# A change to a kernel

A Trainium2 kernel in raw Bass. Each change is traced through the code before it is run; then its result is given, and at the end why.

## The inputs

From the reference program:

~~~python
D_MODEL = 1024
BATCH = 1
SEQ = 256
DEPTH = 2
CTX_LEN = 256
GRID_W = 64
CHUNK = 64
CONV_W = 5
EPS = 1e-6
SSD_HEAD_DIM = 64
SSD_INNER = D_MODEL
SSD_HEADS = SSD_INNER // SSD_HEAD_DIM
SSD_GROUPS = 2
SSD_STATE = 128
SSD_CONV_DIM = SSD_INNER + 2 * SSD_GROUPS * SSD_STATE
GLA_HEADS = 4
GLA_KEY = D_MODEL // 2
GLA_VAL = D_MODEL
GLA_DK = GLA_KEY // GLA_HEADS
GLA_DV = GLA_VAL // GLA_HEADS
GLA_GATE_RANK = 16
GLA_GATE_NORM = 16.0
GDN_DK = 128
GDN_DV = 128
GDN_QK_HEADS = D_MODEL // GDN_DK
GDN_V_HEADS = 2 * GDN_QK_HEADS
GDN_KEY = GDN_QK_HEADS * GDN_DK
GDN_VAL = GDN_V_HEADS * GDN_DV
GDN_CONV_DIM = 2 * GDN_KEY + GDN_VAL
D_FF = ((8 * D_MODEL + 3 * 256 - 1) // (3 * 256)) * 256
EV_SPLITS = (SSD_INNER, SSD_CONV_DIM, SSD_HEADS, SSD_HEADS,
             GLA_KEY, GLA_KEY, GLA_VAL, GLA_VAL, GLA_GATE_RANK, GLA_GATE_RANK)
EV_IN = sum(EV_SPLITS)
EV_OUT = SSD_INNER + GLA_VAL
OD_IN = sum(OD_SPLITS)
OD_OUT = GDN_VAL
~~~

The reference program's inputs, by name, type and shape:

~~~text
x: float32 [1, 256, 1024]
c: float32 [1, 1024]
ctx: float32 [1, 256, 1024]
c_ctx: float32 [1024]
mod_w: float32 [2, 1024, 6144]
mod_b: float32 [2, 6144]
norm_mix: float32 [2, 1024]
norm_ffn: float32 [2, 1024]
ffn_w1: float32 [2, 1024, 2816]
ffn_w3: float32 [2, 1024, 2816]
ffn_w2: float32 [2, 2816, 1024]
ev_w_in: float32 [1, 1024, 5696]
ssd_conv_w: float32 [1, 5, 1536]
ssd_conv_b: float32 [1, 1536]
ssd_dt_bias: float32 [1, 2, 16]
ssd_a_log: float32 [1, 2, 16]
ssd_d: float32 [1, 16]
ssd_norm: float32 [1, 1024]
gla_gate_w: float32 [1, 2, 16, 512]
gla_gate_b: float32 [1, 2, 512]
gla_norm: float32 [1, 256]
ev_w_out: float32 [1, 2048, 1024]
od_w_in: float32 [1, 1024, 6208]
gdn_conv_w: float32 [1, 5, 4096]
gdn_dt_bias: float32 [1, 2, 16]
gdn_a_log: float32 [1, 2, 16]
gdn_norm: float32 [1, 128]
od_w_out: float32 [1, 2048, 1024]
final_norm: float32 [1024]
~~~

## The kernel

This version passes the check below. Parts that the changes do not touch are left out, as marked.

~~~python
from contextlib import ExitStack
import numpy as np
import concourse.bass as bass
from concourse import mybir
P = 128
F32 = mybir.dt.float32
ALU = mybir.AluOpType
ACT = mybir.ActivationFunctionType
AX_X = mybir.AxisListType.X
D = 1024
KC = D // P
CTX = 256
LAT = 256
T = CTX + LAT
TT = T // P
# ... lines 16 to 54 left out
NROW = 144
# ... lines 56 to 94 left out
def gdn_masks():
# ... lines 96 to 102 left out
    for ty in range(2):
        for h in range(2):
            d = h ^ ty
            rows = slice(64 * h, 64 * h + 64)
# ... lines 107 to 181 left out
def pack_weights(w):
# ... lines 183 to 188 left out
    def wide(mat, c0, n, kcs=(KC,)):
# ... lines 190 to 251 left out
def backbone(nc, x_in, w_in, cols_in, rows_in, gate_in, const_in, out):
    plan = make_plan()
    ctx = ExitStack()
    with ctx:
# ... lines 256 to 265 left out
        rows = sb("rows", [1, NROW])
        mod = sb("mod", [P, 2, 48, 2])
        gain = sb("gain", [P, 2, 2, KC, 2])
        wide = sb("wide", [P, 3, T])
        small = sb("small", [P, 1024])
        gl_tmp = sb("gl_tmp", [P, T])
# ... lines 272 to 274 left out
        ws = sb("ws", [P, 9216])
        arena = sb("arena", [P, 20480])
        extra = sb("extra", [P, 3072])
        psum = ctx.enter_context(nc.psum_tensor("psum", [P, 8, 512], F32))
# ... lines 279 to 284 left out
        def area(where, start, *dims):
            n = int(np.prod(dims))
            a = where[:, start:start + n]
            assert start + n <= where.shape[1], (start, dims)
            names = "abcd"[:len(dims)]
            if len(dims) == 1:
                return a
            kw = {names[i]: dims[i] for i in range(len(dims) - 1)}
            return a.rearrange(f"p ({' '.join(names)}) -> p {' '.join(names)}", **kw)
# ... lines 294 to 360 left out
        b_lane = area(small, 896, 4, 32)
        g_state = area(ws, 0, 2, V_H, P)
        g_inv = (area(ws, 4096, 32, 64), area(ws, 6144, 32, 64))
        g_r = (area(ws, 8192, 4, P), area(extra, 2560, 4, P))
        g_vn = area(ws, 8704, 4, P)
# ... lines 366 to 371 left out
        homes = ((ws[:, 0:2048], ws[:, 2048:4096], ws[:, 6144:8192]),
                 (extra[:, 0:2048], ws[:, 2048:4096], ws[:, 0:2048]),
                 (ring[:, 0, :], ring[:, 1, :], ring[:, 2, :]),
                 (extra[:, 0:2048], ring[:, 1, :], ring[:, 2, :]))
        def u_flat(b):
            return homes[b][0]
# ... lines 378 to 388 stand in the diff
            return rs_k[:, i * T:(i + 1) * T] if i < 8 else rs_q[:, (i - 8) * LAT:(i - 7) * LAT]
        def l2_src(i):
            return k1[:, i] if i < 8 else q1[:, i - 8]
# ... lines 392 to 397 stand in the diff
            return d, k, h, TILE_AT[d][k]
        def tiles_done(p):
# ... lines 400 to 408 left out
        def product_bank(n):
            return (item_banks(n)[1], n % 4 // 2 * 256) if n < 8 else (item_banks(n)[1], 0)
# ... lines 411 to 417 stand in the diff
            if i < 8:
                return 2 + i // 4, i % 4
# ... lines 420 to 430 left out
        MOD1_COPIED = {MOD1_SLOTS[m]: MOD1_EARLY + m // 2 for m in range(1, len(MOD1_SLOTS), 2)}
        MOD1_TAKEN = {i + 1: q for i, q in MOD1_COPIED.items()}
# ... lines 433 to 439 stand in the diff
            return ty, ab, 2 * s + ab, ty * 4 + 2 * s + ab
        def batch(b):
# ... lines 442 to 474 left out
        S = {n: sem(n) for n in """
            ab_ln ab_raw beta c_ready decay dt_ln dt_raw edge edge_sums eps_set final_ready gk
            gk_ln gk_raw gl_ready gla_att gla_exp gla_far gla_kdec gla_lv gla_masked gla_near gla_out
            gla_qk gla_scores gla_taken gla_zeroed h_ready hidden k_copied k_tok k_tok1 k_tr k_tr1 l2_ln l2_mul l2_rs
            l2_sq l2_sum merged mix_rs mix_transposed mixed banks_zeroed mod_columns mod_copied mod_rows mod_taken mod1_used rows_copied rows_spread rs scaled
            square square_used ssd_bc ssd_diag ssd_dt ssd_exp ssd_masked ssd_p ssd_pair ssd_r ssd_seg ssd_summed ssd_x ssd_y
            dt_copied dt_turned late_rows late_copied late_columns late_taken summed neg_eg beta_lanes inv_zeroed z_done z_taken z_ready
            """.split()}
        conv_sems = {stage: {n: sem(f"{n}_{stage}") for n in "conv padded silu tr tr_taken".split()}
                     for stage in ("xbc", "qkv")}
        s_masks = sem("gdn_masks_loaded")
# ... lines 486 to 492 stand in the diff
        def drained(eng, b):
            eng.wait_ge(s_drained[b % 4], b // 4 + 1)
        def in_order(eng, steps):
            counts = {}
            def own(ins, s):
                counts[id(s)] = counts.get(id(s), 0) + 1
                eng.wait_ge(s, counts[id(s)])
            def link(ins):
                own(ins.then_inc(steps, 1), steps)
# ... lines 502 to 516 left out
        def seg(s):
# ... lines 518 to 525 left out
        def _(sp):
# ... lines 527 to 529 left out
            sp.dma_start(rows[:, :], rows_in).then_inc(s_in, 16)
            sp.dma_start(const[:, 0:6, :], consts[:, 0:6, :]).then_inc(s_in, 16)
            sp.dma_start(const[:, NCONST - 1:NCONST, :], consts[:, NCONST - 1:NCONST, :]).then_inc(s_in, 16)
            for n, (ncol, kc, release) in enumerate(plan.blocks):
# ... lines 534 to 540 left out
                if n == out1:
# ... lines 542 to 548 left out
                    sp.wait_ge(G["inv"], 4)
# ... lines 550 to 552 left out
                if n >= FIRST + RING:
# ... lines 554 to 556 left out
                    else:
                        sp.wait_ge({"done": s_done, "used": s_used, "rows": S["late_rows"], "z": S["z_done"]}[kind], value)
# ... lines 559 to 563 left out
        def _(pe):
# ... lines 565 to 711 left out
                if q > 0:
                    pe.wait_ge(S["mod_taken"], q)
                mod_products(plan.stages["mod1"][q][0], 7).then_inc(S["mod_rows"], 1)
# ... lines 715 to 721 stand in the diff
                w = mod1_home[:, m % 2, :].rearrange("p (c n) -> p c n", c=KC // 2)
                for c in range(KC // 2):
                    last = mm(psum[32 * c:32 * c + 2, BQ, :], csilu[:, half * KC // 2 + c, :], w[:, c, :],
# ... lines 725 to 736 left out
            def norm_sum(tag, c):
                lo = NORMS[tag][2] * CTX
                pe.wait_ge(S["square"], NORM_AT[tag][0] * KC + c + 1)
                mm(psum[:, 5, lo:T], ones, wide[:, c % 2, lo:T], start=(c == 0), stop=(c == KC - 1)).then_inc(S["square_used"], 1)
            def gemm_and_norm(stage, src, total, tag, meanwhile=None):
                for g in range(D // CB):
                    gemm(stage, g, src, total, lo=NORMS[tag][2] * CTX, meanwhile=meanwhile if g == 0 else None)
# ... lines 744 to 750 left out
            def conv_stage(stage):
                C = conv_sems[stage]
                info = CONVS[stage]
                for g in range(info["tiles"] // 2):
                    src = lambda c, s=span(stage, 2 * g): hT[:, c, s]
# ... lines 756 to 771 left out
            def transpose_conv(stage, t):
# ... lines 773 to 777 left out
                src = dest if dest is not None else conv_out[:, n % 2]
# ... lines 779 to 1024 left out
            def l2_sums(p):
                for i in (2 * p, 2 * p + 1):
# ... lines 1027 to 1029 left out
                    mm(psum[:, 4 + i % 2, l2_span(i)], ones, wide[:, i % 2, l2_span(i)]).then_inc(S["l2_sum"], 1)
            def key_rows(h):
                if h < 2:
                    pe.wait_ge(G["mul"], 8)
# ... lines 1034 to 1045 left out
            def gdn():
                def item(b, nl):
# ... lines 1048 to 1051 left out
                    dec = wide[:, n % 2, :].rearrange("p (u y) -> p u y", y=64)
                    if n == 0:
                        pe.wait_ge(S["l2_ln"], 16)
                        pe.wait_ge(S["l2_mul"], 8)
                        pe.wait_ge(conv_sems["qkv"]["tr_taken"], 16)
                    elif n == 20:
                        pe.wait_ge(G["inv"], 3)
                    if n > 8:
                        pe.wait_ge(G["exp"], n)
                    elif 2 <= n < 8:
                        pe.wait_ge(G["exp"], n - 1)
                    pe.wait_ge(G["dec"], n + 1)
# ... lines 1064 to 1071 left out
                    last.then_inc(G["seg"], 1)
# ... lines 1073 to 1075 left out
                    if n > 8:
                        pe.wait_ge(G["mul"], n)
                    elif n >= 2:
                        pe.wait_ge(G["mul"], n - 1)
# ... lines 1080 to 1091 left out
                                last = mm(psum[halves(h), PB, 64 * q:64 * q + 64], k1[:, hq, at:at + 64], q1[:, hq, at - CTX:at - CTX + 64])
                    last.then_inc(G["kk"], 1)
                def off_diagonal_first(b, halves_of=(0, 1)):
# ... lines 1095 to 1107 stand in the diff
                    base_r = bases(b)[0]
                    for hf in halves_of:
                        pe.wait_ge(G["z_copied"], 2 * b + hf + 1)
                        for u in range(16):
# ... lines 1112 to 1118 stand in the diff
                                else:
                                    last = mm(psum[rows, half_bank(b, hf), cols_], ru, zu)
                        last.then_inc(G["off"], 1)
                def solve(i):
                    c, g = i // 4, i % 4
                    ty, ab, j, e = chunk(c)
                    if g == 0 and c % 2 == 0:
                        pe.wait_ge(G["inv"], c // 2 + 1)
# ... lines 1127 to 1134 left out
                    for v in range(4):
                        for h in range(2):
                            rows = halves(h)
                            o, y = psum[rows, BX, v * P:(v + 1) * P], g_inv[ty][rows, 16 * ab + 4 * g + v, :]
# ... lines 1139 to 1158 left out
                def query_reads(i):
                    c, g = i // 4, i % 4
                    ty, ab, j, e = chunk(c)
                    if i == 16:
                        pe.wait_ge(S["l2_mul"], 16)
# ... lines 1164 to 1186 left out
                def outputs(i):
# ... lines 1188 to 1190 left out
                    pe.wait_ge(G["mask"], 4 if c < 6 else 8)
# ... lines 1192 to 1195 left out
                    for v in range(4):
                        for h in range(2):
                            rows = halves(h)
                            last = mm(psum[rows, BO, v * P:(v + 1) * P], att_unit(c // 2, 16 * ab + 4 * g + v)[rows], g_vn[rows, v, :])
# ... lines 1200 to 1211 left out
                        off_diagonal_first(0)
                off_diagonal_second(0)
                pe.wait_ge(S["k_tok1"], QK_H)
# ... lines 1215 to 1223 stand in the diff
                        reads(i + 1)
                    elif SUMMED < i < 30:
# ... lines 1226 to 1230 left out
                    if i in OFF_SECOND:
                        off_diagonal_second(OFF_SECOND[i], (0,))
                    if i in MOD1_TAKEN:
                        mod1_columns(MOD1_TAKEN[i])
                    for m in range(len(MOD1_SLOTS)):
                        if MOD1_SLOTS[m] == i:
# ... lines 1237 to 1242 stand in the diff
                        off_diagonal_second(OFF_SECOND[i], (1,))
                    if 15 <= i < 31:
# ... lines 1245 to 1249 left out
            mm(psum[:, 7, 0:NROW], ones[0:1, :], rows[0:1, :]).then_inc(S["rows_spread"], 1)
# ... lines 1251 to 1292 left out
        def _(act):
            link, own = in_order(act, steps["act"])
            def f(o, i, func, **kw):
                return nc.scalar.activation(o, i, func, **kw)
            def load_tables(n):
                nc.scalar.add_instruction(mybir.InstLoadActFuncSet(name=nc.get_next_instruction_name(), ins=[], outs=[], act_func_set_id=n))
            def mod_copy(q):
                b = out_of("mod0", q)
                act.wait_ge(s_done, b + 1)
                f(mod_row[:, q * 512:(q + 1) * 512], psum[:, b % 4, :], ACT.Copy).then_inc(s_drained[b % 4], 1)
                act.wait_ge(s_drained[b % 4], b // 4 + 1)
            def late_copy(q):
# ... lines 1305 to 1307 left out
                own(f(late_row, psum[:, 4, :], ACT.Copy).then_inc(S["late_copied"], 1), S["late_copied"])
            def mod1_copy(q, bank):
# ... lines 1310 to 1312 left out
                own(f(mod_piece, psum[:, bank, :], ACT.Copy).then_inc(S["mod_copied"], 1), S["mod_copied"])
            def norm(tag):
# ... lines 1315 to 1321 left out
                for c in range(KC):
# ... lines 1323 to 1326 left out
                    own(f(wide[:, c % 2, lo:T], xT[:, c, lo:T], ACT.Square).then_inc(S["square"], 1), S["square"])
# ... lines 1328 to 1331 left out
                own(f(wide[:, 2, lo:T], wide[:, 2, lo:T], ACT.Exp, scale=-0.5).then_inc(S["rs"], 1), S["rs"])
# ... lines 1333 to 1341 left out
            def conv_stage(stage):
# ... lines 1343 to 1360 left out
                for t in range(n_tiles):
# ... lines 1362 to 1368 left out
                    f(raw[:, t % 2, s0:s1, PAD:PAD + CTX], psum[:, b % 4, s0 * CTX:T].rearrange("p (s t) -> p s t", t=CTX), ACT.Copy).then_inc(s_drained[b % 4], 1)
# ... lines 1370 to 1389 left out
            def z_copy(fill):
                act.wait_ge(S["z_done"], fill + 1)
                g, f_ = fill // 2, fill % 2
                own(f(z0[:, 2 * f_:2 * f_ + 2, g * CB:(g + 1) * CB], psum[:, 2 + fill % 2, :].rearrange("p (a b) -> p a b", a=2),
                      ACT.Copy).then_inc(S["z_taken"], 1), S["z_taken"])
# ... lines 1395 to 1425 left out
            def mixed(tag, n_tiles, at, scale, dest, width):
                for t in range(n_tiles):
                    act.wait_ge(S["mix_transposed"], MIX_AT[tag][0] + t + 1)
                    own(f(dest[:, at + t, :], psum[:, 6 + t % 2, 0:width], ACT.Copy, scale=scale(t)).then_inc(S["mixed"], 1), S["mixed"])
            def keys_and_queries():
                for t in range(8):
# ... lines 1432 to 1435 left out
                    f(q0[:, :, t] if t < 4 else k0[:, :, t - 4], psum[:, b % 4, :].rearrange("p (a b) -> p a b", b=P),
                      ACT.Copy, scale=GLA_DK ** -0.5 if t < 4 else 1.0).then_inc(s_drained[b % 4], 1)
                    act.wait_ge(s_drained[b % 4], b // 4 + 1)
            def gla():
# ... lines 1440 to 1476 left out
                def far_copy(p):
# ... lines 1478 to 1481 left out
                    own(f(att0[:, n % 2].rearrange("p a b -> p (a b)"), psum[:, 1, 256 * (j % 2):256 * (j % 2) + 256], ACT.Copy).then_inc(S["gla_far"], 1), S["gla_far"])
# ... lines 1483 to 1529 left out
            def l2_squares(p):
                for i in (2 * p, 2 * p + 1):
                    if i - 1 > 0:
                        act.wait_ge(S["l2_sum"], i - 1)
                    own(f(wide[:, i % 2, l2_span(i)], l2_src(i), ACT.Square).then_inc(S["l2_sq"], 1), S["l2_sq"])
            def l2_scales(first):
# ... lines 1536 to 1540 left out
                own(f(r, r, ACT.Exp, scale=-0.5, bias=eps_col[:, 1:2] if first else 0.0).then_inc(S["l2_rs"], 1), S["l2_rs"])
# ... lines 1542 to 1548 left out
            def gdn():
                def item(b, nl):
                    n, t = item_no(b, nl), nl % 4
                    PA = item_banks(n)[0]
                    act.wait_ge(G["seg"], n + 1)
# ... lines 1554 to 1557 left out
                    else:
                        ins = f(att_ctx[:, 8 * t:8 * t + 8, :], psum[:, PA, :].rearrange("p (a b) -> p a b", b=64), ACT.Exp)
                    own(ins.then_inc(G["exp"], 1), G["exp"])
# ... lines 1561 to 1574 stand in the diff
                    s, ty, e0 = batch(b)
                    y = g_inv[ty]
                    for hf in range(2):
                        act.wait_ge(G["off"], 2 * b + hf + 1)
                        for h in range(2):
                            d = h ^ ty
                            rows = slice(64 * h + 32 * d, 64 * h + 32 * d + 32)
                            at = 32 * (1 - d)
                            ins = f(y[rows, 16 * hf:16 * hf + 16, at:at + 32],
                                    psum[rows, half_bank(b, hf), :].rearrange("p (u c) -> p u c", c=32), ACT.Copy, scale=-1.0)
                    own(ins.then_inc(G["inv"], 1), G["inv"])
                def key_rows(h):
                    act.wait_ge(S["k_tr1"], h + 1)
                    own(f(k_tok1[:, :, h * P:(h + 1) * P], psum[:, 6 + h % 2, :].rearrange("p (a b) -> p a b", a=TT),
                          ACT.Copy).then_inc(S["k_tok1"], 1), S["k_tok1"])
# ... lines 1590 to 1631 left out
                def squares(c, g):
                    act.wait_ge(G["o_taken"], 4 * (c - 4) + g + 1)
                    ab = chunk(c)[1]
                    for v in range(4 * g, 4 * g + 4):
                        link(f(wide[:, 0, 0:P], o1[:, ab, v * P:(v + 1) * P], ACT.Square,
# ... lines 1637 to 1640 left out
                act.wait_ge(S["l2_mul"], 8)
# ... lines 1642 to 1648 left out
                gate(1)
                for g in range(2, 6):
                    gate(g)
# ... lines 1652 to 1670 stand in the diff
                        read_scaled(i + 1)
                    if slot_item(i):
# ... lines 1673 to 1678 stand in the diff
                    if i in OFF_SECOND:
                        inverse(OFF_SECOND[i], 1)
                    if i in OFF_TAKEN:
                        inverse_off(OFF_TAKEN[i])
# ... lines 1683 to 1700 left out
            for i in range(2):
# ... lines 1702 to 1705 left out
                f(dtT[:, half], psum[32:64, b % 4, 0:CTX], ACT.Copy).then_inc(s_drained[b % 4], 1)
                act.wait_ge(s_drained[b % 4], b // 4 + 1)
            own(f(stat[:, 0:1], stat[:, 0:1], ACT.Copy).then_inc(S["gl_ready"], 1), S["gl_ready"])
            own(f(stat[:, 1:2], stat[:, 1:2], ACT.Copy).then_inc(S["dt_copied"], 1), S["dt_copied"])
# ... lines 1710 to 1727 left out
        def _(dve):
            link, own = in_order(dve, steps["dve"])
            V = nc.vector
            def tt(o, a, b, op):
                return V.tensor_tensor(o, a, b, op)
# ... lines 1733 to 1738 left out
            def bc(a, axis, n):
                sh = list(a.shape)
                sh.insert(axis, n)
                return a.unsqueeze(axis).to_broadcast(sh)
# ... lines 1743 to 1751 left out
            def late_taken(q):
                at = 4 * (MOD_FIRST + q)
                dve.wait_ge(S["late_columns"], q + 1)
                own(tt(mod[:, 0, at:at + 4], psum[:, 5, 0:8].rearrange("p (a b) -> p a b", b=2),
                       bc(cl("mod_b", at, 4), 2, 2), ALU.add).then_inc(S["late_taken"], 1), S["late_taken"])
            def mod1_taken(q):
                dve.wait_ge(S["mod_columns"], q + 2)
                own(tt(mod[:, 1, 4 * q:4 * q + 4], psum[:, 7, 0:8].rearrange("p (a b) -> p a b", b=2),
                       bc(cl("mod_b", 48 + 4 * q, 4), 2, 2), ALU.add).then_inc(S["mod_taken"], 1), S["mod_taken"])
            def norm(tag):
                i, which, s_lo = NORMS[tag]
                dve.wait_ge(S["rs"], NORM_AT[tag][0] + 1)
                for c in range(KC):
                    for s in range(s_lo, 2):
                        x, r, h = xT[:, c, seg(s)], wide[:, 2, seg(s)], hT[:, c, seg(s)]
                        if tag == "fin":
                            own(stt(x, x, cl("final", c), r, ALU.mult, ALU.mult).then_inc(S["final_ready"], 1), S["final_ready"])
# ... lines 1769 to 1772 left out
                        own(stt(h, x, gain[:, i, which, c, s:s + 1], r, ALU.mult, ALU.mult).then_inc(S["scaled"], 1), S["scaled"])
            def l2_scaled(tiles):
                dve.wait_ge(S["l2_rs"], 1)
                for i in tiles:
                    a = l2_src(i)
                    own(tt(a, a, l2_rs(i), ALU.mult).then_inc(S["l2_mul"], 1), S["l2_mul"])
            def l2_taken(p):
                for i in (2 * p, 2 * p + 1):
                    dve.wait_ge(S["l2_sum"], i + 1)
                    own(copy(l2_rs(i), psum[:, 4 + i % 2, l2_span(i)]).then_inc(S["l2_ln"], 1), S["l2_ln"])
            def conv_stage(stage):
                C = conv_sems[stage]
                info = CONVS[stage]
                def evac(t):
# ... lines 1787 to 1790 left out
                    src = psum[:, 6 + n % 2, :].rearrange("p (a b) -> p a b", a=TT)
# ... lines 1792 to 1795 left out
                    own(copy(dest, src).then_inc(C["tr_taken"], 1), C["tr_taken"])
                own(V.memset(ws[:, 0:1040], 0.0).then_inc(C["padded"], 1), C["padded"])
                for t in range(info["tiles"]):
# ... lines 1799 to 1824 left out
                    if stage == "qkv" and t == 6:
                        dve.wait_ge(S["edge"], 2)
                        own(ts(neg_eg, eg, -1.0, None, ALU.mult).then_inc(S["neg_eg"], 1), S["neg_eg"])
# ... lines 1828 to 1834 left out
            def ssd():
# ... lines 1836 to 1841 left out
                for g in range(SSD_G):
                    for d in DIRS:
                        own(tt(g_mask[:, d, g], psum[:, g, :].rearrange("p (a b) -> p a b", a=TT), bc(upto_incl[d], 1, TT), ALU.mult).then_inc(S["ssd_masked"], 1), S["ssd_masked"])
# ... lines 1845 to 1848 left out
                def inputs(m):
                    d, k = m // 3, m % 3
                    j = TILE_AT[d][k]
                    own(tt(xw[m % 2], per_head(x0[:, j]), bc(edge[:, j, d * 16:d * 16 + 16], 2, SSD_P), ALU.mult).then_inc(S["ssd_x"], 1), S["ssd_x"])
                def scores(w):
# ... lines 1854 to 1861 left out
                    own(tt(p_seg[:, w % 2], e_seg[:, w % 2], g_dt[:, w % 2], ALU.mult).then_inc(S["ssd_p"], 1), S["ssd_p"])
                def add_diag(q):
# ... lines 1864 to 1866 left out
                    own(tt(y, y, psum[:, 6 + q % 2, :], ALU.add).then_inc(S["ssd_summed"], 1), S["ssd_summed"])
                def accumulate(v):
# ... lines 1869 to 1877 left out
                    if k == 3:
                        own(tt(y, y, ytmp, ALU.add).then_inc(S["ssd_y"], 1), S["ssd_y"])
# ... lines 1880 to 1883 left out
                    own(tt(st0[:, g], st0[:, g], psum[:, 0, :], ALU.add).then_inc(S["ssd_y"], 1), S["ssd_y"])
# ... lines 1885 to 1898 left out
                own(tt(y0, y0, z0, ALU.mult).then_inc(S["summed"], 1), S["summed"])
# ... lines 1900 to 1902 left out
                for t in range(8):
                    y = y0[:, :, t * P:(t + 1) * P]
                    own(tt(y, y, bc(group_rs[:, :, t // 4], 2, P), ALU.mult).then_inc(S["merged"], 1), S["merged"])
            def gate_taken(j):
                dve.wait_ge(S["gk_ln"], j + 1)
                own(stt(gk[:, j], psum[:, 4:6, :], 0.0, gtmp.rearrange("p (a b) -> p a b", a=2), ALU.min, ALU.subtract).then_inc(S["gk"], 1), S["gk"])
            def gla():
# ... lines 1910 to 1918 left out
                def weigh(p):
# ... lines 1920 to 1924 left out
                    for b in range(LEV):
                        n = 1 << b
                        o = e[:, b].rearrange("p h (k u i) -> p (h k) u i", u=2, i=n)
                        src = bass.AP(low.tensor, low.offset, [low.ap[0], [2 * n, P // n], [to_high + n, 2], [1, n]])
# ... lines 1929 to 1950 left out
                def attention(p):
# ... lines 1952 to 1954 left out
                    own(tt(near[:, :, 0:NEAR * 32], psum[:, 0, 0:2 * NEAR * 32].rearrange("p (h c) -> p h c", h=2),
                           bc(near_mask[d], 1, 2), ALU.mult).then_inc(S["gla_masked"], 1), S["gla_masked"])
                    if k % 2 == 0:
                        V.tensor_reduce(near[:, :, NEAR * 32:], near[:, :, 0:NEAR * 32].rearrange("p h (l c) -> p h c l", c=32), AX_X, ALU.add)
                    else:
                        if n > 0:
                            dve.wait_ge(S["gla_att"], n)
                        own(V.tensor_reduce(near_sum, near.rearrange("p h (l c) -> p h c l", c=32), AX_X, ALU.add).then_inc(S["gla_near"], 1), S["gla_near"])
                    if k < 3:
                        kd = kdec0[:, p % 3]
                        dve.wait_ge(S["gla_exp"], LEVEL_UNITS * (p + 1))
                        own(tt(kd, kd, k_tok0[:, j, h0 * P:(h0 + 2) * P], ALU.mult).then_inc(S["gla_kdec"], 1), S["gla_kdec"])
# ... lines 1967 to 1969 left out
                own(V.memset(psum[:, 1, :], 0.0).then_inc(S["gla_zeroed"], 1), S["gla_zeroed"])
# ... lines 1971 to 2007 left out
            def ffn(i):
                lo = i * CTX
                for g in range(D_FF // CB):
                    for ff in range(2):
# ... lines 2012 to 2015 left out
                        tt(hidden[:, t, lo:T], gate_act[:, t % 4, lo:T], psum[:, b % 4, lo:T], ALU.mult).then_inc(s_drained[b % 4], 1)
                        dve.wait_ge(s_drained[b % 4], b // 4 + 1)
                        own(ts(stat[:, 31:32], stat[:, 31:32], 0.0, None, ALU.mult).then_inc(S["hidden"], 1), S["hidden"])
                residual(f"dn{i}", i, 1)
            def gdn():
                def item(b, nl):
                    n, t = item_no(b, nl), nl % 4
                    PB, first = product_bank(n)
                    dve.wait_ge(G["exp"], n + 1)
                    dve.wait_ge(G["kk"], products_of(n))
                    if nl < 4:
                        u = u_flat(b)[:, 512 * t:512 * t + 512].rearrange("p (x v c) -> p x v c", v=2, c=32)
                        ins = tt(u, u, bc(psum[:, PB, first:first + 256].rearrange("p (x c) -> p x c", c=32), 2, 2), ALU.mult)
                    else:
                        for i in range(2):
                            a = att_half(b, t, i).rearrange("p (h v c) -> p h v c", v=2, c=64)
                            ins = tt(a, a, bc(psum[:, PB, 128 * i:128 * i + 128].rearrange("p (h c) -> p h c", c=64), 2, 2), ALU.mult)
                    own(ins.then_inc(G["mul"], 1), G["mul"])
                def to_lanes(b):
# ... lines 2035 to 2041 stand in the diff
                    for k in ks:
                        w = 32 - k
                        tmp = lane_tmp[:, 0:k * w].rearrange("p (r c) -> p r c", c=w)
                        link(tt(tmp, bc(lane_m[:, k, 0:k], 2, w), bc(lane_r[:, k, k:32], 1, k), ALU.mult))
                        link(tt(lane_r[:, 0:k, k:32], lane_r[:, 0:k, k:32], tmp, ALU.subtract))
                def from_lanes(b):
# ... lines 2048 to 2064 stand in the diff
                            stt(st, st, g_last[:, 1 ^ ty, e, v:v + 1], psum[:, BS[1], v % 4 * P:(v % 4 + 1) * P], ALU.mult, ALU.add)
                        dve.wait_ge(G["s_scaled"], i - 3)
                    for d in DIRS:
# ... lines 2068 to 2070 left out
                        elif d == 0:
                            ins = tt(st, st, psum[:, BS[d], :], ALU.add)
                    own(ins.then_inc(G["s"], 1), G["s"])
                def add_values(i):
# ... lines 2075 to 2078 left out
                    for v in range(4):
                        at = (4 * g + v) * P
                        ins = stt(g_r[i % 2][:, v], psum[:, BR, v * P:(v + 1) * P], neg_eg[:, e, 4 * g + v:4 * g + v + 1],
                                  v1[:, j, at:at + P], ALU.mult, ALU.add)
# ... lines 2083 to 2090 left out
                def collect_reads(i):
# ... lines 2092 to 2094 left out
                    for v in range(4):
                        at = (4 * g + v) * P
                        o = o1[:, ab, at:at + P]
                        ins = stt(o, psum[:, BQ, v * P:(v + 1) * P], eg[:, e, 4 * g + v:4 * g + v + 1], o, ALU.mult, ALU.add)
                    own(ins.then_inc(G["q_taken"], 1), G["q_taken"])
                def collect(i):
# ... lines 2101 to 2106 left out
                    own(tt(o, o, psum[:, BO, :], ALU.add).then_inc(G["o_taken"], 1), G["o_taken"])
                for nl in range(4):
                    item(0, nl)
                to_lanes(0)
# ... lines 2111 to 2120 stand in the diff
                        add_values(i + 1)
                    if i >= 24:
                        collect_reads(i)
                    if i in TO_LANES:
                        to_lanes(TO_LANES[i])
                    eliminate(*slot_steps(i))
# ... lines 2127 to 2143 left out
            own(V.memset(psum[:, 0:5, :], 0.0).then_inc(S["banks_zeroed"], 1), S["banks_zeroed"])
            link(V.memset(eps_col[:, 0:1], EPS))
            own(V.memset(eps_col[:, 1:2], float(np.log(GDN_DK ** -0.5))).then_inc(S["eps_set"], 1), S["eps_set"])
# ... lines 2147 to 2155 left out
            own(tt(dt, psum[:, 7, 0:128].rearrange("p (a b) -> p a b", a=TT), bc(row_bc[:, 0:32], 1, TT), ALU.add).then_inc(S["dt_raw"], 1), S["dt_raw"])
            dve.wait_ge(S["dt_ln"], 1)
            link(stt(dt, dt, 0.0, tmp128, ALU.max, ALU.add))
            own(stt(da, dt, -1.0, bc(a_exp[:, 0:32], 1, TT), ALU.mult, ALU.mult).then_inc(S["decay"], 1), S["decay"])
# ... lines 2160 to 2168 left out
            for ty in range(2):
                for h in range(2):
                    d, rows = h ^ ty, halves(h)
# ... lines 2172 to 2179 left out
            for ty in range(2):
                for h in range(2):
                    d, rows = h ^ ty, halves(h)
# ... lines 2183 to 2186 left out
            own(V.transpose(b_lane.rearrange("p a b -> p (a b)"), beta.rearrange("p a b -> p (a b)")).then_inc(S["beta_lanes"], 1), S["beta_lanes"])
# ... lines 2188 to 2194 left out
        def _(pool):
            link, own = in_order(pool, steps["pool"])
            G_ = nc.gpsimd
            def tt(o, a, b):
                return G_.tensor_tensor(o, a, b, ALU.mult)
            def bc(a, axis, n):
                sh = list(a.shape)
                sh.insert(axis, n)
                return a.unsqueeze(axis).to_broadcast(sh)
            pool.wait_ge(S["decay"], 1)
            pool.wait_ge(conv_sems["xbc"]["tr_taken"], 10)
            for u in range(32):
                w, d = u // 2, u % 2
                at = d * 16 + w % 4 * 4
                if u > 1:
                    pool.wait_ge(S["ssd_seg"], u - 1)
                own(tt(g_decay[:, d], bc(da[:, w // 4, at:at + 4], 2, P), bc(upto_incl[d], 1, 4)).then_inc(S["ssd_r"], 1), S["ssd_r"])
# ... lines 2212 to 2218 stand in the diff
                    link(G_.memset(lane_r_flat(b), 0.0))
                    own(G_.tensor_copy(lane_r_flat(b)[:, 0:1024:33], b_lane[:, 2 * ty + s]).then_inc(G["r_init"], 1), G["r_init"])
                def item(b, nl):
# ... lines 2222 to 2233 stand in the diff
                    pool.wait_ge(G["mul"], n + 1)
                    for i in range(2):
                        a = att_half(b, t, i).rearrange("p (u c) -> p u c", c=64)
                        ins = tt(a, a, bc(g_upto[ty], 1, 4))
                    own(ins.then_inc(G["mask"], 1), G["mask"])
# ... lines 2239 to 2241 left out
                lanes_init(0)
                item(0, 2)
# ... lines 2244 to 2263 stand in the diff
                        mask(*slot_item(i))
            pool.wait_ge(S["beta_lanes"], 1)
# ... lines 2266 to 2269 left out
def kernel(**inputs):
# ... lines 2271 to 2274 left out
    arrays = {"x": xT, "w": pack_weights(w), "cols": pack_columns(w), "rows": pack_rows(w),
# ... lines 2276 to 2284 left out
~~~

## The check

Each version is built for the chip and then run in the instruction-level simulator with its race detector on. The run must end, and the outputs must be finite and agree with the reference within bounds. A version can fail by a data race, a semaphore race, a deadlock, NaN or inf, wrong values, a read of memory that it has not written, or a refusal by the build. The simulator fills memory that was never written with NaN and refuses most reads of bytes that still belong to an earlier tile. The race detector takes semaphore waits and drains, with what follows from them, as order. Queue order serves between TensorE's matmuls and transposes, except in the row-tile case below; on another engine it does not order a compute instruction's write after an earlier compute instruction's read, whatever the distance. It also counts as data races, when nothing orders them, two engines on one PSUM bank and 32-partition quadrant, reads included; two matmuls from different row tiles of one tiling mode into one bank and quadrant; and two Pool instructions in which different Q7 cores both read or both write the same 16 partitions, the cores being counted from each operand's start partition. A wait on an engine's compute instruction covers its earlier compute instructions. Most reads of SBUF or PSUM bytes last written under another tensor's name are refused, padding included.

## Change 1, to the kernel above

~~~diff
--- before.py
+++ after.py
@@ -378,11 +378,19 @@
         def u_part(b):
             return u_flat(b).rearrange("p (a x u c) -> p a x u c", a=4, x=2, u=8)
         def lanes(b):
+            if b == 1:
+                return area(ws, 8192, 32, 32), area(extra, 2048, 32, 32)
             return area(homes[b][1], 0, 32, 32), area(homes[b][1], 1024, 32, 32)
         def lane_r_flat(b):
-            return homes[b][1][:, 1024:2048]
+            return extra[:, 2048:3072] if b == 1 else homes[b][1][:, 1024:2048]
         def bases(b):
+            if b == 1:
+                return area(ws, 8192, 32, 32), u_part(1)[:, :, 0]
             return area(homes[b][2], 0, 32, 32), area(homes[b][2], 1024, 32, 32)
+        def turned(b, m):
+            return bases(b)[1][:, m // 8, m % 8] if b == 1 else bases(b)[1][:, m]
+        def z_home(b, hf):
+            return extra[:, 2560:3072] if (b, hf) == (1, 1) else wide[:, 2 if b == 1 else 1 + hf, :]
         rs_k = arena[:, 16384:20480]
         rs_q = ws[:, 4096:6144]
         def l2_rs(i):
@@ -392,6 +400,7 @@
         def l2_span(i):
             return slice(0 if i < 8 else CTX, T)
         lane_tmp = gl_tmp[:, 0:256]
+        pool_tmp = gl_tmp[:, 256:512]
         att_ctx = v1[:, 0:2, :].rearrange("p a b -> p (a b)").rearrange("p (m l) -> p m l", l=64)
         def pair_at(p):
             d, k, h = p % 2, p // 2 % 4, p // 8 * 2
@@ -411,7 +420,7 @@
         def products_of(n):
             return min(n + 1, 4) if n < 8 else n - 3
         def half_bank(b, hf):
-            return ((4, 5), (7, 3), (0, 1), (0, 1))[b][hf]
+            return ((4, 5), (7, 2), (0, 1), (0, 1))[b][hf]
         def item_no(b, nl):
             return 4 * b + nl if nl < 4 else 12 + 4 * (b - 2) + nl
         def slot_item(i):
@@ -433,7 +442,7 @@
         assert len(MOD1_TAKEN) == len(MOD1_SLOTS) // 2
         OFF_FIRST = {12: 2, 20: 3}
         OFF_SECOND = {13: 2, 21: 3}
-        OFF_TAKEN = {0: 1, 14: 2, 22: 3}
+        OFF_TAKEN = {14: 2, 22: 3}
         def chunk(c):
             s, cc = c // 4, c % 4
             ty, ab = cc // 2, (0, 1, 1, 0)[cc]
@@ -486,7 +495,7 @@
         s_x = sem("stream_loaded")
         s_levels = sem("level_masks_loaded")
         G = {n: sem(f"gdn_{n}") for n in """
-            dec seg exp kk mul mask r_init r_out z z_copied off inv diag
+            dec seg exp kk mul mask r_init laned eliminated r_out z z_copied off inv diag
             ks r v_added x vs_taken vn_taken sd s s_scaled q q_scaled q_taken o o_taken
             """.split()}
         block = ctx.enter_context(nc.Block())
@@ -715,7 +724,7 @@
             def mod1_half(m):
                 q, half = MOD1_EARLY + m // 2, m % 2
                 if m == 0:
-                    pe.wait_ge(G["inv"], 2)
+                    pe.wait_ge(G["inv"], 1)
                 if half == 0:
                     pe.wait_ge(S["mod_copied"], q)
                 pe.wait_ge(s_mod1[m % 2], 16 * (m // 2 + 1))
@@ -1095,13 +1104,12 @@
                     pe.wait_ge(G["r_out"], b + 1)
                     if b >= 2:
                         pe.wait_ge(G["mul"], item_no(b, 7) + 1)
-                    base_t = bases(b)[1]
                     for hf in halves_of:
                         for u in range(16):
                             m = 16 * hf + u
                             for p in (0, 64):
                                 last = mm(psum[p + 32:p + 64, half_bank(b, hf), 32 * u:32 * u + 32],
-                                          u_part(b)[p:p + 32, m // 8, 1, m % 8], base_t[p:p + 32, m])
+                                          u_part(b)[p:p + 32, m // 8, 1, m % 8], turned(b, m)[p:p + 32])
                         last.then_inc(G["z"], 1)
                 def off_diagonal_second(b, halves_of=(0, 1)):
                     s, ty, e0 = batch(b)
@@ -1112,7 +1120,7 @@
                             m = 16 * hf + u
                             for h in range(2):
                                 rows = slice(64 * h + 32, 64 * h + 64)
-                                zu, ru = wide[rows, 1 + hf, 32 * u:32 * u + 32], base_r[rows, m]
+                                zu, ru = z_home(b, hf)[rows, 32 * u:32 * u + 32], base_r[rows, m]
                                 cols_ = slice(32 * u, 32 * u + 32)
                                 if h ^ ty == 0:
                                     last = mm(psum[64 * h:64 * h + 32, half_bank(b, hf), cols_], zu, ru)
@@ -1215,9 +1223,10 @@
                 for g in range(4, 8):
                     drained(pe, out_of("z1", g))
                 off_diagonal_first(1)
-                off_diagonal_second(1)
                 for i in range(32):
                     solve(i)
+                    if i == 3:
+                        pe.wait_ge(G["inv"], 2)
                     if i > 16:
                         outputs(i - 1)
                     if 3 <= i <= SUMMED:
@@ -1237,6 +1246,8 @@
                             mod1_half(m)
                     if i < 28:
                         state_steps(i)
+                    if i == 0:
+                        off_diagonal_second(1)
                     if i in OFF_FIRST:
                         off_diagonal_first(OFF_FIRST[i], (1,))
                     if i in OFF_SECOND:
@@ -1561,14 +1572,17 @@
                 def z_copies(b):
                     for hf in range(2):
                         act.wait_ge(G["z"], 2 * b + hf + 1)
-                        own(f(wide[:, 1 + hf, :], psum[:, half_bank(b, hf), :], ACT.Copy).then_inc(G["z_copied"], 1), G["z_copied"])
+                        own(f(z_home(b, hf), psum[:, half_bank(b, hf), :], ACT.Copy).then_inc(G["z_copied"], 1), G["z_copied"])
                 def inverse(b, h):
                     s, ty, e0 = batch(b)
                     y = g_inv[ty]
                     src = bases(b)[h ^ ty]
                     for i in range(2):
                         rows = slice(64 * h + 32 * i, 64 * h + 32 * i + 32)
-                        ins = f(y[rows, :, 32 * i:32 * i + 32], src[rows], ACT.Copy)
+                        to = y[rows, :, 32 * i:32 * i + 32]
+                        if b == 1 and h ^ ty == 1:
+                            to = to.rearrange("p (a u) c -> p a u c", a=4)
+                        ins = f(to, src[rows], ACT.Copy)
                     if h == 1:
                         own(ins.then_inc(G["diag"], 1), G["diag"])
                 def inverse_off(b):
@@ -1652,19 +1666,14 @@
                     key_rows(2 * g - 4)
                     key_rows(2 * g - 3)
                 gate(6)
-                act.wait_ge(S["inv_zeroed"], 1)
                 act.wait_ge(G["r_out"], 1)
                 z_copies(0)
+                act.wait_ge(S["inv_zeroed"], 1)
                 inverse(0, 0)
                 inverse(0, 1)
                 gate(7)
+                inverse_off(0)
                 load_tables(LOG_EXP)
-                inverse_off(0)
-                act.wait_ge(S["inv_zeroed"], 2)
-                act.wait_ge(G["r_out"], 2)
-                z_copies(1)
-                inverse(1, 0)
-                inverse(1, 1)
                 for i in range(32):
                     take(i)
                     if 3 <= i < SUMMED - 1:
@@ -1673,6 +1682,15 @@
                         item(*slot_item(i))
                     if 4 <= i < 28:
                         scale_state(i)
+                    if i == 0:
+                        z_copies(1)
+                    if i == 1:
+                        act.wait_ge(S["inv_zeroed"], 2)
+                        act.wait_ge(G["r_out"], 2)
+                        inverse(1, 0)
+                    if i == 2:
+                        inverse(1, 1)
+                        inverse_off(1)
                     if i in OFF_FIRST:
                         z_copies(OFF_FIRST[i])
                         inverse(OFF_FIRST[i], 0)
@@ -2035,7 +2053,11 @@
                     s, ty, e0 = batch(b)
                     lane_m = lanes(b)[0]
                     link(V.transpose(lane_m.rearrange("p c r -> p (c r)"), u_part(b)[:, :, 0].rearrange("p a u c -> p c a u")))
-                    link(tt(lane_m, lane_m, bc(b_lane[:, 2 * ty + s], 1, 32), ALU.mult))
+                    ins = tt(lane_m, lane_m, bc(b_lane[:, 2 * ty + s], 1, 32), ALU.mult)
+                    if b == 1:
+                        own(ins.then_inc(G["laned"], 1), G["laned"])
+                        return
+                    link(ins)
                     dve.wait_ge(G["r_init"], b + 1)
                 def eliminate(b, ks):
                     lane_m, lane_r = lanes(b)
@@ -2048,17 +2070,18 @@
                     lane_r = lanes(b)[1]
                     base_r, base_t = bases(b)
                     if b == 1:
-                        dve.wait_ge(G["z"], 2)
+                        dve.wait_ge(G["eliminated"], 1)
                     elif b == 3:
                         dve.wait_ge(G["inv"], 3)
-                    V.transpose(base_t.rearrange("p m r -> p r m"), lane_r)
+                    if b == 1:
+                        V.transpose(base_t.rearrange("p a u r -> p r a u"), lane_r)
+                    else:
+                        V.transpose(base_t.rearrange("p m r -> p r m"), lane_r)
                     own(V.transpose(base_r.rearrange("p m c -> p c m"), lane_r.rearrange("p r c -> p c r")).then_inc(G["r_out"], 1), G["r_out"])
                 def update(i):
                     c, g = i // 4, i % 4
                     ty, ab, j, e = chunk(c)
                     dve.wait_ge(G["sd"], i + 1)
-                    if i == 0:
-                        dve.wait_ge(G["diag"], 2)
                     if c > 0:
                         for v in range(4 * g, 4 * g + 4):
                             st = g_state[:, 1, v]
@@ -2111,10 +2134,12 @@
                 eliminate(0, range(31, 24, -1))
                 for nl in range(4):
                     item(1, nl)
+                to_lanes(1)
                 eliminate(0, range(24, 0, -1))
                 from_lanes(0)
-                to_lanes(1)
-                eliminate(1, range(31, 0, -1))
+                dve.wait_ge(S["l2_rs"], 2)
+                l2_scaled(range(8, 16))
+                own(V.memset(g_inv[0].rearrange("p a b -> p (a b)"), 0.0).then_inc(S["inv_zeroed"], 1), S["inv_zeroed"])
                 from_lanes(1)
                 for i in range(32):
                     if SUMMED - 1 <= i < 31:
@@ -2212,7 +2237,7 @@
             def gdn():
                 def lanes_init(b):
                     s, ty, e0 = batch(b)
-                    if b > 0:
+                    if b > 1:
                         pool.wait_ge(G["r_out"], b)
                     if b == 2:
                         pool.wait_ge(s_done, out_of("z1", 7) + 1)
@@ -2222,12 +2247,23 @@
                     s, ty, e0 = batch(b)
                     n, t = item_no(b, nl), nl % 4
                     if n in (8, 20):
-                        pool.wait_ge(G["off"], 4 if n == 8 else 6)
+                        pool.wait_ge(G["off"], 2 if n == 8 else 6)
                     if n >= 2:
                         pool.wait_ge(G["seg"], n - 1)
                     v = 8 * (t % 2)
                     own(tt(wide[:, n % 2, :].rearrange("p (u y) -> p u y", y=64), bc(das[:, e0 + t // 2, v:v + 8], 2, 64),
                            bc((g_span if nl < 4 else g_upto)[ty], 1, 8)).then_inc(G["dec"], 1), G["dec"])
+                def eliminate(b):
+                    lane_m, lane_r = lanes(b)
+                    for k in range(31, 0, -1):
+                        w = 32 - k
+                        tmp = pool_tmp[:, 0:k * w].rearrange("p (r c) -> p r c", c=w)
+                        link(tt(tmp, bc(lane_m[:, k, 0:k], 2, w), bc(lane_r[:, k, k:32], 1, k)))
+                        ins = G_.tensor_tensor(lane_r[:, 0:k, k:32], lane_r[:, 0:k, k:32], tmp, ALU.subtract)
+                        if k > 1:
+                            link(ins)
+                        else:
+                            own(ins.then_inc(G["eliminated"], 1), G["eliminated"])
                 def mask(b, nl):
                     s, ty, e0 = batch(b)
                     n, t = item_no(b, nl), nl % 4
@@ -2244,20 +2280,17 @@
                 item(0, 3)
                 for nl in range(4):
                     item(1, nl)
-                pool.wait_ge(S["l2_mul"], 8)
-                pool.wait_ge(S["l2_rs"], 2)
-                for i in range(8, 16):
-                    a = l2_src(i)
-                    tt(a, a, l2_rs(i)).then_inc(S["l2_mul"], 1)
-                pool.wait_ge(S["l2_mul"], 16)
-                own(G_.memset(g_inv[0].rearrange("p a b -> p (a b)"), 0.0).then_inc(S["inv_zeroed"], 1), S["inv_zeroed"])
                 lanes_init(1)
-                pool.wait_ge(G["inv"], 1)
-                own(G_.memset(g_inv[1].rearrange("p a b -> p (a b)"), 0.0).then_inc(S["inv_zeroed"], 1), S["inv_zeroed"])
-                lanes_init(2)
+                pool.wait_ge(G["laned"], 1)
+                eliminate(1)
                 for i in range(32):
                     if slot_item(i):
                         item(*slot_item(i))
+                    if i == 0:
+                        pool.wait_ge(G["inv"], 1)
+                        G_.memset(g_inv[1].rearrange("p a b -> p (a b)"), 0.0).then_inc(S["inv_zeroed"], 1)
+                        pool.wait_ge(S["inv_zeroed"], 2)
+                        lanes_init(2)
                     if i in TO_LANES and i > 4:
                         lanes_init(TO_LANES[i])
                     if slot_item(i) and slot_item(i)[1] >= 4:
~~~

### Trace

**Step 1. The hunks.**
- Batch 1 homes: `lanes(1)` = ws 8192:9216 and extra 2048:3072. `bases(1)` = ws 8192:9216 and the x=0 blocks of `u_part(1)` in extra 0:2048. New `turned` and `z_home`.
- `pool_tmp` = gl_tmp 256:512.
- `half_bank(1)`: (7,3) to (7,2).
- `OFF_TAKEN` loses slot 0. New semaphores `laned`, `eliminated`.
- PE: `mod1_half` waits inv 1, `turned` and `z_home` are used, `off_diagonal_second(1)` moves to the end of i=0, inv 2 is awaited after `solve(3)`.
- ACT: batch 1 work moves into i=0, 1, 2, and `inverse_off(0)` precedes the table load.
- DVE: `to_lanes(1)` moves up and signals `laned`. DVE takes the q scaling and the g_inv[0] memset, and its batch 1 elimination and its diag wait go.
- Pool: `eliminate(1)` is new, the g_inv[1] memset and `lanes_init(2)` move to i=0, and item 8 waits off 2.

**Step 2. Do the batch 1 lane buffers have an order?** DVE writes lane_m (ws 8192:9216) with a linked transpose, then multiplies and increments `laned`. Pool runs `lanes_init(1)` on extra 2048:3072 with `link` and `own`, then waits `laned` 1. Each Pool product and subtract is linked, and the last (k=1) increments `eliminated`. DVE's `from_lanes(1)` waits `eliminated` 1 before writing base_r over lane_m and base_t over u x=0. The earlier transpose that read u x=0 is linked. DVE no longer needs `r_init` 2, since it only reads lane_r after Pool is done.

**Step 3. Does `eliminate` on Pool compute the same?** First trip k=31: w=1, tmp 31 elements. Middle k=16: 16·16 = 256, exactly `pool_tmp`. Last k=1: w=31, tmp 31. The local `tt` multiplies, and the subtract is written as `G_.tensor_tensor(..., ALU.subtract)`. All operands are in SBUF and float32, legal for Pool. Every access starts at partition 0, so each core keeps its own 16 partitions. DVE's `lane_tmp` is gl_tmp 0:256, disjoint. Other users of gl_tmp 256:512 at that time are not printed.

**Step 4. Shapes.** `base_t.rearrange("p a u r -> p r a u")` has three free dims (32,4,8), as the input of `to_lanes` has. Output block r has its 32 lanes in order a·8+u, and `turned(1, m)` reads `[:, m//8, m%8]`. m=0 gives (0,0), m=17 gives (2,1), m=31 gives (3,7). The off-diagonal x=1 blocks stay intact for `off_diagonal_first(1)`. In `inverse`, `h ^ ty == 1` selects `bases(1)[1]`, four-dimensional, and `to` is split with a=4 to match.

**Step 5. z_home.** For (1,0) it is wide[:,2], for (1,1) extra 2560:3072, 512 elements each. The latter overlays lane_r(1). `z_copies(1)` waits z 4 for that half; the PE reached it after `r_out` 2, which DVE signals after both transposes read lane_r. wide[:,2] was read by `off_diagonal_second(0)`, and ACT passed off 2 in `inverse_off(0)` first.

**Step 6. Item 8's shorter wait.** Pool writes wide[:,0] for n=8 and wide[:,1] for n=9. Batch 0's z in wide[:,1] is read before off 2. Batch 1's z no longer touches wide[:,1]. Off 2 suffices.

**Step 7. Overlays with `g_r` and `g_vn`.** `g_r[0]` is ws 8192:8704 and `g_vn` ws 8704:9216, together base_r(1). `g_r[1]` is z_home(1,1). ACT's `read_scaled(i + 1)` starts at i=3, so `g_r[0]` is first written for 4, after `inverse_off(1)` at i=2 waited off 4 and ACT waited its own inv. The diag own-wait covers ACT's reads of base_r. For `g_vn`, `outputs` first runs for 16, but the writer in `take` is left out. If it wrote at i=0 it would strike base_r; the printed consumers only need it from 16.

**Step 8. Removed diag wait.** `update(0)` writes g_state, ws 0:4096. Batch 1 no longer lives there. Batch 0's u (ws 0:2048) is read by the PE before `sd` 1, and a wait on a PE instruction covers its earlier ones. DVE's own uses of lanes(0) end with the `r_out` wait.

**Step 9. Query scaling.** DVE waits `l2_rs` 2, runs `l2_scaled(range(8, 16))` with own counts 9 to 16, then memsets g_inv[0] over rs_q. Does the PE's loop read scaled q1? Item 8's `dec` wait no longer implies this. But `solve(0)` waits inv 1, which follows ACT's `inv_zeroed` 1, which follows `l2_mul` 16. That closes the reads of q1.

**Step 10. `inv_zeroed` from two engines.** DVE makes 1; Pool's increment comes after inv 1, hence after ACT's wait on 1. Only both give 2. The memset of g_inv[1] (ws 6144:8192, also bases(0)) follows inv 1, past all batch 0 readers. ACT's `inverse(1, 0)` waits for 2.

**Step 11. Deadlock?** Pool needs `laned` (DVE, before its later elimination). DVE needs `eliminated`. The PE needs `r_out` 2 before its loop. ACT's i=0 `take(0)` needs `solve(0)`, then z 3 and 4, already issued. PE's off-second at i=0 needs z_copied 4, given by ACT at i=0. ACT at i=1 needs Pool's memset, which needs inv 1 only. inv 2 comes at ACT i=2 after `take(2)`; the PE issues `solve(1..3)` before waiting. `mod1_half` waiting only inv 1 avoids a cycle if a slot lies before i=2. DVE's `update(0)` lies beyond `from_lanes(1)`. No cycle on printed lines.

**Step 12. Banks.** Banks 7 and 2 carry batch 1 until ACT's inverse_off at i=2. Bank 2 is free at the start: the PE drains z1 outputs 4 to 7. In the loop, the wait after `solve(3)` precedes `reads(4)`. Bank 7 is also used by mod1 columns at `MOD1_SLOTS[1] + 1`. The values of BX, BS, BR and MOD1_SLOTS are left out; the move from 3 to 2 together with the inv 1 wait fits BQ being 3. Old data in the unwritten quadrants is finite, and `z_copies` results there are unread.

**Step 13. Weighing.** No printed line yields a fault. Remaining risks are a race on bank 7 or 2 in i=0 to 2, on gl_tmp 256:512, or on the old contents of ws 8192:9216 and extra 2048:3072. The riskiest new access is base_r(1) in the place of `g_r[0]`, closed by ACT's off 4 wait in `inverse_off(1)` before `read_scaled(4)`. The forecast is a pass, with a data race as the alternative.

Verdict before the run: it passes the check (chance of passing: 73 in 100).

### Result

The version passed the check. It also gave the right result on a Trainium2 chip.

## Why change 1 passed

A near version failed with a data race:

~~~text
RaceCondition: Single-core race (core 0)
WRITE(ws_sb) without proper synchronization with prior op WRITE(ws_sb) which is Pool instruction #113, but this WRITE is only synchronized with Pool instructions through #112.
Prior Instruction I-13747 :  PL Memset wait:S[gdn_inv]>=1 out=[dt.float32@ws_sb_set+6144:[[9216, 128], [1, 2048]]] mode=Const constant=0  update:S[inv_zeroed]++1
Current Instruction I-9424 : ACT Activation wait:S[gdn_off]>=3 out=[dt.float32@ws_sb_set+301056:[[9216, 32], [64, 16], [1, 32]]] in=[dt.float32@psum_set+134656:[[4096, 32], [1, 512]], 0, -1, 0] func=ActivationFunctionType.Copy 
~~~

From that version to this one:

~~~diff
--- before.py
+++ after.py
@@ -443,5 +443,5 @@
         OFF_FIRST = {12: 2, 20: 3}
         OFF_SECOND = {13: 2, 21: 3}
-        OFF_TAKEN = {0: 1, 14: 2, 22: 3}
+        OFF_TAKEN = {14: 2, 22: 3}
         def chunk(c):
             s, cc = c // 4, c % 4
@@ -725,5 +725,5 @@
                 q, half = MOD1_EARLY + m // 2, m % 2
                 if m == 0:
-                    pe.wait_ge(G["inv"], 2)
+                    pe.wait_ge(G["inv"], 1)
                 if half == 0:
                     pe.wait_ge(S["mod_copied"], q)
~~~

The easiest place to break is `g_inv[1]`, ws 6144:8192. Pool now clears it inside its loop at i=0, after `pool.wait_ge(G["inv"], 1)`, and ACT then fills it. The order comes from `act.wait_ge(S["inv_zeroed"], 2)` at ACT i=1. DVE and Pool give one increment each, so 2 includes Pool's memset. Only afterwards do `inverse(1, 0)`, `inverse(1, 1)` and `inverse_off(1)` write.

The near version still had `0: 1` in `OFF_TAKEN`, so ACT also ran `inverse_off(1)` at i=0, before that wait. Its message names the pair. The Pool memset writes 2048 elements from 6144. The ACT copy waits `S[gdn_off]>=3`, which is 2·1+0+1, and writes at 301056 = 32·9216 + 6144, partition 32 of `g_inv[1]`. ACT had covered Pool only through #112, and the memset is #113. Removing the entry leaves the single call at i=2.

The rule is the checker's: another engine's write needs a semaphore wait that covers the earlier write. The Trainium skill's architecture page likewise calls unsynced concurrent access to one memory a real hazard. The stray call would also have added an early `G["inv"]` increment, whose effect was not run. The message does not bear on the change of the `mod1_half` wait from 2 to 1.

The trace in hindsight. Step 10 decided it: the g_inv[1] memset follows inv 1, only both engines' increments reach 2, and ACT's `inverse(1, 0)` waits for 2. Step 7 places `inverse_off(1)` at i=2, after that wait. Steps 3, 7, 12 and 13 rested on left-out lines: other users of gl_tmp 256:512, the writer of `g_vn`, the values of BX, BS, BR and `MOD1_SLOTS`, and the guess that BQ is 3. The pass shows that none of them hid a fault that the check finds, and the chip run gave the right result; it does not show that BQ is 3. The access ranked riskiest, base_r(1) beside `g_r[0]`, is not the one where the near version broke.

To carry over. When a buffer's clearing moves to another engine's loop, list every call that writes the buffer, those reached through slot tables such as `OFF_TAKEN` included, and check that each comes after the wait on the clear.
